# A change to a kernel

A Trainium2 kernel in raw Bass. Each change is traced through the code before it is run; then its result is given, and at the end why.

## The inputs

From the reference program:

~~~python
D_MODEL = 1024
BATCH = 1
SEQ = 256
DEPTH = 1
HEAD_DIM = 64
N_HEADS_MIX = D_MODEL // HEAD_DIM
N_FOX = N_HEADS_MIX // 2
N_MOBA = N_HEADS_MIX - N_FOX
FOX_W = N_FOX * HEAD_DIM
MOBA_W = N_MOBA * HEAD_DIM
IN_COLS = 3 * FOX_W + N_FOX + 3 * MOBA_W
FOX_Q_BLOCK = 128
MOBA_BLOCK = 256
MOBA_TOPK = 3
MOBA_Q_CHUNK = 16
N_BUCKETS = 32
MAX_DISTANCE = 128
N_MEM = 256
N_CROSS_HEADS = 4
CROSS_HEAD_DIM = D_MODEL // N_CROSS_HEADS
N_EXPERTS = 32
TOP_K = 4
D_EXPERT = D_MODEL
SWIGLU_LIMIT = 7.0
SWIGLU_ALPHA = 1.702
EXPERT_BLOCK = 128
DEEPNORM_ALPHA = (2 * DEPTH) ** 0.25
DEEPNORM_BETA = (8 * DEPTH) ** -0.25
LN_EPS = 1e-5
kernel_name = "fox_moba_hymba_deepnorm_moe"
_drawn_inputs = setup_inputs
def setup_inputs(seed: int = 0) -> dict:
    key = jax.random.key(seed)
    ks = jax.random.split(key, 24)
    D, L, F, E = D_MODEL, DEPTH, D_EXPERT, N_EXPERTS
    beta = DEEPNORM_BETA
    def nrm(k, shape, scale):
        return jax.random.normal(k, shape, jnp.float32) * scale
    col_scale = jnp.concatenate([
        jnp.ones((2 * FOX_W,), jnp.float32), jnp.full((FOX_W,), beta, jnp.float32),
        jnp.ones((N_FOX + 2 * MOBA_W,), jnp.float32), jnp.full((MOBA_W,), beta, jnp.float32)])
    return {
        "x": nrm(ks[0], (BATCH, SEQ, D), 1.0),
        "mem": nrm(ks[1], (BATCH, N_MEM, D), 1.0),
        "w_in": nrm(ks[2], (L, D, IN_COLS), D ** -0.5) * col_scale,
        "b_forget": 3.0 + nrm(ks[3], (L, N_FOX), 1.0),
        "w_mix_out": nrm(ks[4], (L, D, D), beta * D ** -0.5),
        "rel_bias": nrm(ks[5], (N_BUCKETS, N_MOBA), 0.5),
        "ln1_g": 1.0 + nrm(ks[6], (L, D), 0.02),
        "ln1_b": nrm(ks[7], (L, D), 0.02),
        "w_cq": nrm(ks[8], (L, D, D), D ** -0.5),
        "w_ck": nrm(ks[9], (L, D, D), D ** -0.5),
        "w_cv": nrm(ks[10], (L, D, D), beta * D ** -0.5),
        "w_co": nrm(ks[11], (L, D, D), beta * D ** -0.5),
        "ln2_g": 1.0 + nrm(ks[12], (L, D), 0.02),
        "ln2_b": nrm(ks[13], (L, D), 0.02),
        "w_router": nrm(ks[14], (L, D, E), D ** -0.5),
        "b_router": nrm(ks[15], (L, E), 0.01),
        "w_gate_up": nrm(ks[16], (L, E, D, 2 * F), beta * D ** -0.5),
        "b_gate_up": nrm(ks[17], (L, E, 2 * F), 0.01),
        "w_down": nrm(ks[18], (L, E, F, D), beta * F ** -0.5),
        "b_down": nrm(ks[19], (L, E, D), 0.01),
        "ln3_g": 1.0 + nrm(ks[20], (L, D), 0.02),
        "ln3_b": nrm(ks[21], (L, D), 0.02),
    }
def setup_inputs(seed=0):
    import zlib
    import numpy as np
    out = dict(_drawn_inputs(seed))
    spreads = {}
    factors = {'rel_bias': 2.713,
     'b_router': 20.811,
     'b_gate_up': 26.391,
     'b_down': 8.0,
     'ln3_g': 8.725,
     'ln3_b': 8.12}
    for name, (base, spread) in spreads.items():
        noise = np.random.default_rng([zlib.crc32(name.encode()), seed]).standard_normal(out[name].shape)
        drawn = base * np.exp(spread * noise) if base else spread * noise
        out[name] = __import__('jax').numpy.asarray(drawn.astype(out[name].dtype))
    for name, factor in factors.items():
        out[name] = (out[name] * factor).astype(out[name].dtype)
    return out
~~~

## The kernel

This version passes the check below. Parts that the changes do not touch are left out, as marked.

~~~python
import math
from contextlib import ExitStack
import numpy as np
import concourse.bass as bass
from concourse import mybir
P = 128
D = 1024
T = 256
TT = T // P
KD = D // P
HD = 64
NFOX = 8
# ... lines 13 to 16 left out
NMEM = 256
NCH = 4
CHD = D // NCH
NE = 32
# ... lines 21 to 27 left out
HALF = 512
CAP = 64
NBUCKETS, MAXDIST = 32, 128
XB = T // CAP - 1
NQ = NE * XB
# ... lines 33 to 39 left out
C_SEL = C_STR + P
C_MASK = C_SEL + P
# ... lines 42 to 49 left out
NCONST = C_HM + P
# ... lines 51 to 54 left out
CH = 6
GUC = 4
GUJ = KD // GUC
DNJ = KD // (CH - GUC)
# ... lines 59 to 101 left out
def prefix_jobs():
# ... lines 103 to 118 left out
    for what, *n in CROSS:
# ... lines 120 to 123 left out
        order += ([("cqk", s)] if s < NCH else []) + ([("cpt", s - 1)] if 0 <= s - 1 < NCH else [])
        order += [("co", s - 2)] if 0 <= s - 2 < NCH else []
    order += [("gw", 0)]
    jobs = {name: (n % 8, n // 8) for n, name in enumerate(order)}
# ... lines 128 to 132 left out
def hybrid_layer(nc, x, mem, w_in, b_forget, w_mix_out, rel_bias, ln1_g, ln1_b, w_cq, w_ck, w_cv, w_co,
                 ln2_g, ln2_b, w_router, b_router, w_gate_up, b_gate_up, w_down, b_down, ln3_g, ln3_b,
# ... lines 135 to 141 left out
    with ctx:
        ctx.enter_context(nc.allow_non_contiguous_dma("rows of weights, skewed and broadcast rows"))
        def sb(name, shape, dt=f32):
            return ctx.enter_context(nc.sbuf_tensor(name, shape, dt))
# ... lines 146 to 148 left out
        K = sb("K", [P, NCONST])
        x_nat = sb("x_nat", [P, TT, D])
        reg_a = sb("reg_a", [P, 2048])
        reg_bc = sb("reg_bc", [P, 2, KD, T])
        reg_b, reg_c = reg_bc[:, 0, :, :], reg_bc[:, 1, :, :]
# ... lines 154 to 161 stand in the diff
        lncol = sb("lncol", [P, 4, KD])
        wf = sb("wf", [P, KD, NFOX])
        bf = sb("bf", [NFOX, 1])
        rel1 = sb("rel1", [NBUCKETS + 1, NMOBA])
        c8 = sb("c8", [P, 3 * P])
        ccol = sb("ccol", [P, TT, NFOX])
        negmax = sb("negmax", [P, NH + NCH, TT])
        psums = sb("psums", [P, NH + NCH, TT])
        rsums = sb("rsums", [P, NH + NCH, TT])
        stats = sb("stats", [P, 3, TT, 2, 6])
        mv = sb("mv", [P, 3, TT, 2])
        rstd = sb("rstd", [P, 3, TT, 2])
        wr = sb("wr", [P, KD, NE])
# ... lines 175 to 188 left out
        rsb = PT[:, 0, TT * TOPK * NE:HALF].rearrange("p (t c) -> p t c", t=TT)
        gbw = NCt[:, :, :].rearrange("p a b -> p (a b)")[:, 0:512].rearrange("p (s k e) -> p s k e", s=2, k=KD)
# ... lines 191 to 195 left out
        cand = sb("cand", [NQ, 4])
        Pq = sb("Pq", [NQ, MAXX])
        ctl = sb("ctl", [1, MAXX + 1], i32)
        lng = [reg_a[:, 0:1024], x_nat[:, 0, :], x_nat[:, 0, :]]
# ... lines 200 to 211 stand in the diff
        mem_nat = reg_a[:, :].rearrange("p (t d) -> p t d", t=2)
        x2 = mem_nat
        y3 = mem_nat
        qT = reg_q[:, 0:2048].rearrange("p (i t) -> p i t", i=NPAIR)
        probsT = [PT[:, 0, 0:3 * P], PT[:, 1, 0:3 * P], NCt[:, 0, :], NCt[:, 1, :]]
        kT = reg_k[:, :].rearrange("p (i t) -> p i t", i=NH // 2)
# ... lines 218 to 235 stand in the diff
        gate_ps, up_ps, xy_ps, tr_ps = bank[0], bank[1], bank[2], bank[3]
        acc = [[bank[4], bank[5]], [bank[6], bank[7]]]
        t5_dram = nc.dram_tensor("t5_rows", (NMOBA, 3 * P), f32).ap()
        filled = [sem(f"filled{b}") for b in range(8)]
# ... lines 240 to 251 left out
        bdn_in = sem("bdn_in")
# ... lines 253 to 272 left out
        gained2_dve = sem("gained2_dve")
        x2_pool, x2_dve = sem("x2_pool"), sem("x2_dve")
# ... lines 275 to 283 left out
        moe_zeroed = sem("moe_zeroed")
# ... lines 285 to 291 left out
        gu_done, gu_read = sem("gu_done"), sem("gu_read")
        g_ready, sig_ready, gs_ready, h_ready = sem("g_ready"), sem("sig_ready"), sem("gs_ready"), sem("h_ready")
# ... lines 294 to 304 left out
        def wait_filled(eng, name):
            b, n = JOB[name]
            eng.wait_ge(filled[b], n + 1)
# ... lines 308 to 310 left out
        def B(name):
            return bank[JOB[name][0]]
# ... lines 313 to 316 left out
        def group_tile(g):
            s = GROUPS.index(g) % GSLOTS
            return ring[:, s, :].rearrange("p (k n) -> p k n", n=HALF)
# ... lines 320 to 325 left out
        def group_source(g):
# ... lines 327 to 329 left out
            else:
                w = {"ck": w_ck, "cv": w_cv, "wo": w_mix_out, "cq": w_cq, "co": w_co}[g[:2]][0]
                w = w[:, int(g[2]) * HALF:(int(g[2]) + 1) * HALF]
            return w.rearrange("(k p) n -> p k n", p=P)
        def chunk_source(e, c):
            if c < GUC:
                w = w_gate_up[0][bass.ds(e, 1), c * GUJ * P:(c + 1) * GUJ * P, :]
                return w.rearrange("o (p j) n -> p (o j) n", p=P)
            w = w_down[0][bass.ds(e, 1), (c - GUC) * DNJ * P:(c - GUC + 1) * DNJ * P, :]
# ... lines 339 to 345 stand in the diff
                return rows_of(ring[:, c, :], c)
            if e == 1 and c < NEARLY:
                return rows_of(early[c], c)
            return rows_of(ring[:, (c - NEARLY) % CH, :], c)
        block = ctx.enter_context(nc.Block())
        @block.sync
        def _(sp):
            def load_small(g):
                if g == "qf":
                    sp.dma_start(K[:, 0:P], consts[:, 0:P]).then_inc(ident_in, 16)
                    for tt in range(TT):
                        sp.dma_start(x_nat[:, tt, :], x[0, tt * P:(tt + 1) * P, :]).then_inc(x_in, 16)
                    sp.dma_start(wf[:, :, :], w_in[0][:, 3 * FW:3 * FW + NFOX].rearrange("(k p) n -> p k n", p=P)).then_inc(wf_in, 16)
                    sp.dma_start(bf[:, :], b_forget[0].rearrange("(h o) -> h o", o=1)).then_inc(wf_in, 16)
                elif g == "kf":
                    sp.dma_start(K[:, P:NCONST], consts[:, P:NCONST]).then_inc(const_in, 16)
                    sp.wait_ge(rel_one, 1)
                    sp.dma_start(rel1[0:NBUCKETS, :], rel_bias).then_inc(rel_in, 16)
                elif g == "vf":
                    sp.dma_start(mem_nat, mem[0].rearrange("(t p) d -> p t d", p=P)).then_inc(mem_in, 16)
                elif g == "vm":
                    for i, v in enumerate((ln1_g, ln1_b, ln2_g, ln2_b)):
                        sp.dma_start(lncol[:, i, :], v[0].rearrange("(k p) -> p k", p=P)).then_inc(lncol_in, 16)
                    sp.dma_start(wr[:, :, :], w_router[0].rearrange("(k p) n -> p k n", p=P)).then_inc(router_in, 16)
                    sp.dma_start(brow[:, :], b_router.to_broadcast([P, NE])).then_inc(router_in, 16)
            for n, g in enumerate(GROUPS):
                load_small(g)
                if n >= GSLOTS:
                    wait_filled(sp, (GROUPS[n - GSLOTS], 1))
                sp.dma_start(group_tile(g), group_source(g)).then_inc(group_in[n % GSLOTS], 16)
            def load_chunk(e, c, fixed=None):
                sp.dma_start(chunk_tile(c, fixed), chunk_source(e, c)).then_inc(chunk_in[c], 16)
            def wait_used(c, n):
                if c == GUC - 1:
                    sp.wait_ge(gu_done, n)
                elif c == CH - 1:
                    sp.wait_ge(y_done, n)
                else:
                    counted = c + 1 if c < GUC else c
                    sp.wait_ge(chunks_used, n * (CH - 2) + (counted - (CH - 2)))
# ... lines 386 to 392 stand in the diff
                load_chunk(0, GROUPS.index(g) % GSLOTS, 0)
            for c in range(NEARLY, CH):
                wait_used(c - NEARLY, 1)
                sp.wait_ge(chunk_in[c], 16)
                load_chunk(1, c)
            for c in range(CH):
                if c < NEARLY:
                    wait_used(c - NEARLY + CH, 1)
                    sp.wait_ge(chunk_in[c], 32)
# ... lines 402 to 404 left out
            with sp.Fori(3, NE) as n:
# ... lines 406 to 408 left out
            sp.wait_ge(tables_ready, 1)
            pairs = sp.value_load(ctl[0:1, MAXX:MAXX + 1], min_val=0, max_val=MAXX // 2)
            with sp.If(pairs > 0):
                with sp.Fori(0, pairs * 2) as m:
                    e = sp.value_load(ctl[0:1, bass.ds(m, 1)], min_val=0, max_val=NE - 1)
# ... lines 414 to 416 left out
            for tt in range(TT):
                for half in range(2):
                    cols = slice(half * HALF, (half + 1) * HALF)
                    sp.wait_ge(biased, TT * tt + half + 1)
                    sp.dma_start(out[0, tt * P:(tt + 1) * P, cols], y3[:, tt, cols]).then_inc(stored, 16)
            sp.wait_ge(stored, 16 * TT * 2)
        @block.gpsimd
        def _(pool):
# ... lines 425 to 428 left out
            def normalise(h, wid):
                pool.wait_ge(rsum_ready, h + 1)
                for tt, (a, b) in enumerate(wid):
                    last = nc.gpsimd.tensor_scalar(L[:, h % 4, a:b], L[:, h % 4, a:b],
                                                   rsums[:, h, tt:tt + 1], None, ALU.mult)
                last.then_inc(probs_ready, 1)
            def gain_and_bias(i, dst, tag):
                pool.wait_ge(ln_in[i], 32)
                for tt in range(TT):
                    wait_filled(pool, (tag, tt, 1))
                    nc.gpsimd.tensor_tensor(dst[:, tt, :], dst[:, tt, :], lng[i], ALU.mult).then_inc(gained, 1)
                    pool.wait_ge(gained, TT * i + tt + 1)
                    nc.gpsimd.tensor_tensor(dst[:, tt, :], dst[:, tt, :], lnb[i], ALU.add).then_inc(ln_out, 1)
            for h in range(NH):
                normalise(h, [(0, P), (P, 3 * P)])
            gain_and_bias(0, x1, "x1T")
            pool.wait_ge(lncol_in, 64)
            pool.wait_ge(router_in, 32)
            for i in range(2):
                last = nc.gpsimd.tensor_tensor(gbw[:, i, :, :], wr[:, :, :],
                                               lncol[:, 2 + i, :].rearrange("p (k e) -> p k e", e=1).to_broadcast([P, KD, NE]),
                                               ALU.mult)
# ... lines 451 to 465 stand in the diff
            def chain(ins):
                steps[0] += 1
                ins.then_inc(act_step, 1)
                act.wait_ge(act_step, steps[0])
            def load_ln(i, g, b):
                act.dma_start(lng[i], g.to_broadcast([P, D])).then_inc(ln_in[i], 16)
                act.dma_start(lnb[i], b.to_broadcast([P, D])).then_inc(ln_in[i], 16)
            def copy(name, dst, src=None, scale=1.0):
                wait_filled(act, name)
                evac(nc.scalar.activation(dst, B(name)[:, :] if src is None else src, ACT.Copy, scale=scale), name)
            def two(name):
                return B(name)[:, :].rearrange("p (a t) -> p a t", a=2)
            for j in (0, 2):
                copy(("xT", j), reg_b[:, 2 * j:2 * j + 2, :], B(("xT", j))[:, :].rearrange("p (a t) -> p a t", a=2))
# ... lines 480 to 482 left out
            copy(("qf", 0), qT[:, 0:2, :], two(("qf", 0)), HD ** -0.5)
            copy(("qf", 1), qT[:, 2:4, :], two(("qf", 1)), HD ** -0.5)
            copy(("t5", 0), t5row, B(("t5", 0))[0:NMOBA, 0:3 * P])
            wait_evacuated(act, ("t5", 0))
            act.dma_start(t5_dram, t5row).then_inc(t5_stored, 16)
            for j in (0, 2):
                copy(("mT", j), reg_c[:, 2 * j:2 * j + 2, :], B(("mT", j))[:, :].rearrange("p (a t) -> p a t", a=2))
# ... lines 490 to 492 left out
            copy(("vf", 0), reg_v[:, 0, 0:HALF])
            def evac_projection(g, j):
                if g == "qm":
                    copy((g, j), qT[:, 4 + 2 * j:6 + 2 * j, :], two((g, j)), HD ** -0.5)
                elif (g, j) == ("vm", 0):
                    copy((g, j), reg_v[:, 0, HALF:D])
                elif g[:2] == "cv":
                    c = int(g[2]) * HALF
                    copy((g, j), vc[:, j, c:c + HALF])
                elif g[:2] == "cq" and j == 0:
                    i = 4 * int(g[2])
                    copy((g, j), qcT[:, i:i + 2, :], B((g, j))[:, :].rearrange("p (a t) -> p a t", a=2), CHD ** -0.5)
            def exps(h, wid, src=None):
                act.wait_ge(logits_max, h + 1)
                for tt, (a, b) in enumerate(wid):
# ... lines 508 to 511 left out
            for what, *n in MIXER:
                if what == "p":
                    if n[0] == "cv1":
                        nc.scalar.activation(warm[:, 0:1], K[:, C_EPS:C_EPS + 1], ACT.Sqrt)
# ... lines 516 to 519 left out
                if 0 <= s - 1 < NPAIR:
                    for h in (2 * (s - 1), 2 * (s - 1) + 1):
                        copy(("pt", h), probsT[h % 4], B(("pt", h))[:, 0:3 * P])
                if 0 <= s - 2 < NPAIR:
                    i = s - 2
                    copy(("o", i), oT[:, i, :], B(("o", i))[:, 0:T])
# ... lines 526 to 530 left out
            def std(i, tt):
                act.wait_ge(var_ready, TT * i + tt + 1)
                nc.scalar.activation(rstd[:, i, tt, 0:1], mv[:, i, tt, 1:2], ACT.Sqrt,
                                     bias=K[:, C_EPS:C_EPS + 1]).then_inc(std_ready, 1)
# ... lines 535 to 548 left out
            for what, *n in CROSS:
# ... lines 550 to 553 left out
                if s < NCH:
                    evac(exps(NH + s, [(0, 256), (256, 512)], B(("cqk", s))), ("cqk", s))
                if 0 <= s - 1 < NCH:
                    h = s - 1
                    if h >= 2:
                        wait_filled(act, ("co", h - 2))
                    copy(("cpt", h), PT[:, h % 2, :])
                if 0 <= s - 2 < NCH:
                    h = s - 2
                    copy(("co", h), ocT[:, 2 * h:2 * h + 2, :], B(("co", h))[:, :].rearrange("p (a t) -> p a t", a=2))
# ... lines 564 to 573 stand in the diff
                nc.scalar.activation(x2[:, tt, cols], x1[:, tt, cols], ACT.Identity, scale=rstd[:, 1, tt, 1:2],
                                     bias=nmr[:, tt:tt + 1]).then_inc(xn_ready, 1)
            def four(name):
                return B(name)[:, :].rearrange("p (k t) -> p k t", k=4)
# ... lines 578 to 587 stand in the diff
                last = nc.scalar.activation(E[:, tt, :], lg[:, tt, :], ACT.Exp, bias=ntop[:, tt:tt + 1])
            last.then_inc(gexp_ready, 1)
            nc.scalar.activation(warm[:, 3:4], K[:, C_EPS:C_EPS + 1], ACT.Sigmoid)
            def evac_xgT(half, m):
                act.wait_ge((xgTa_done, xgTb_done)[half], m)
                nc.scalar.activation(xgT[:, 4 * half:4 * half + 4, :],
                                     (xy_ps, tr_ps)[half][:, :].rearrange("p (k c) -> p k c", k=4),
# ... lines 595 to 597 left out
            def pair(p, last=False):
                for i in range(2):
                    act.wait_ge(g_ready, p * 2 + (i + 1))
                    nc.scalar.activation(sig, gbuf, ACT.Sigmoid, scale=SW_ALPHA).then_inc(sig_ready, 1)
                    if i == 0:
                        act.wait_ge(sgT_done, p + 1)
                        nc.scalar.activation(SgT[:, :, :], xy_ps[:, :].rearrange("p (i t) -> p i t", i=2),
                                             ACT.Copy).then_inc(sgT_sb, 1)
                    elif not last:
                        evac_xgT(1, p + 2)
                        evac_xgT(0, p + 2)
# ... lines 609 to 614 stand in the diff
            pair(NE // 2 - 1, last=True)
            act.wait_ge(tables_ready, 1)
            extra = act.value_load(ctl[0:1, MAXX:MAXX + 1], min_val=0, max_val=MAXX // 2)
            with act.If(extra > 0):
                evac_xgT(1, NE // 2 + 1)
# ... lines 620 to 622 left out
            nc.scalar.activation(warm[:, 4:5], K[:, C_EPS:C_EPS + 1], ACT.Sqrt)
            std(2, 0)
            act.wait_ge(tile_done, 2)
            for half in range(2):
                last = nc.scalar.activation(y3[:, 1, half * HALF:(half + 1) * HALF], acc[1][half][:, :], ACT.Identity,
                                            accum_out=sums3[:, half:half + 1])
            chain(last)
            chain(nc.scalar.activation(sums3[:, 2:3], sums3[:, 0:1], ACT.Copy, scale=-1.0 / D))
            nc.scalar.activation(sums3[:, 3:4], sums3[:, 1:2], ACT.Identity, scale=-1.0 / D,
                                 bias=sums3[:, 2:3]).then_inc(mean_ready, 1)
            act.wait_ge(mean_ready, 1)
            for half in range(2):
                last = nc.scalar.activation(y3[:, 1, half * HALF:(half + 1) * HALF], acc[1][half][:, :], ACT.Square,
                                            bias=sums3[:, 3:4], accum_out=sums3[:, 4 + half:5 + half])
            chain(last)
            chain(nc.scalar.activation(mv[:, 2, 1, 0:1], sums3[:, 4:5], ACT.Identity, scale=1.0 / D,
                                       bias=K[:, C_EPS:C_EPS + 1]))
            nc.scalar.activation(rstd[:, 2, 1, 0:1], sums3[:, 5:6], ACT.Sqrt, scale=1.0 / D,
                                 bias=mv[:, 2, 1, 0:1]).then_inc(std_ready, 1)
        @block.vector
        def _(dve):
# ... lines 644 to 648 left out
            def copy(name, dst, src=None):
                wait_filled(dve, name)
                evac(nc.vector.tensor_copy(dst, B(name)[:, :] if src is None else src), name)
# ... lines 652 to 654 left out
            for j in (1, 3):
                copy(("xT", j), reg_b[:, 2 * j:2 * j + 2, :], two(("xT", j)))
            wait_filled(dve, ("f", 0))
            dve.wait_ge(wf_in, 32)
            evac(nc.vector.tensor_scalar(fz[:, 0, :], B(("f", 0))[0:NFOX, 0:T], bf[:, 0:1], None, ALU.add), ("f", 0))
            wait_evacuated(dve, ("f", 0))
            nc.vector.scalar_tensor_tensor(out=fz[:, 1, :], in0=fz[:, 0, :], scalar=-1.0, in1=fz[:, 0, :],
                                           op0=ALU.mult, op1=ALU.max).then_inc(fz_ready, 1)
# ... lines 663 to 729 left out
            def residual_half(i, src, dst, name, tt, half):
                wait_filled(dve, name)
                cols = slice(half * HALF, (half + 1) * HALF)
# ... lines 733 to 736 left out
            def variance(i, tt):
                nc.vector.bn_aggr(mv[:, i, tt, :], stats[:, i, tt, :, :].rearrange("p a b -> p (a b)")).then_inc(var_ready, 1)
# ... lines 739 to 742 left out
            def residual(i, src, dst, groups, tag):
                for tt in range(TT):
# ... lines 745 to 749 left out
                    for half in range(2):
                        cols = slice(half * HALF, (half + 1) * HALF)
                        nc.vector.tensor_scalar(dst[:, tt, cols], dst[:, tt, cols], mv[:, i, tt, 0:1], rstd[:, i, tt, 1:2],
                                                ALU.subtract, ALU.mult).then_inc(xhat_ready, 1)
                dve.wait_ge(lncol_in, 64)
                for tt in range(TT):
                    name = (tag, tt, 1)
                    wait_filled(dve, name)
                    for k in range(4):
                        last = nc.vector.tensor_scalar(reg_b[:, 4 + k, tt * P:(tt + 1) * P], B(name)[:, k * P:(k + 1) * P],
                                                       lncol[:, 2 * i, 4 + k:5 + k], lncol[:, 2 * i + 1, 4 + k:5 + k],
                                                       ALU.mult, ALU.add)
                    evac(last, name)
            wait_filled(dve, ("o", NH // 2 - 1))
            residual(0, x_nat, x1, ("wo0", "wo1"), "x1T")
            dve.wait_ge(zeroed, 1)
            nc.vector.tensor_copy(SEL[:, 0:NE], K[:, C_STK:C_STK + NE])
            for what, *item in CROSS:
# ... lines 768 to 771 left out
                if 1 <= h <= NCH:
                    wait_evacuated(dve, ("cqk", h - 1))
                    nc.vector.reciprocal(rsums[:, NH + h - 1, :], psums[:, NH + h - 1, :]).then_inc(rsum_ready, 1)
                if h < NCH:
                    name = ("cqk", h)
# ... lines 777 to 780 left out
            nc.vector.tensor_reduce(out=gsum2[:, :, :], in_=gbw[:, :, :, :].rearrange("p s k e -> p s e k"), op=ALU.add,
# ... lines 782 to 786 left out
            evac(nc.vector.tensor_tensor(brow[:, :], B(name)[:, NE:2 * NE], brow[:, :], ALU.add), name)
            wait_evacuated(dve, name)
            def scaled(tt):
                inverse_std(1, tt)
                chain(nc.vector.tensor_scalar(nmr[:, tt:tt + 1], mv[:, 1, tt, 0:1], rstd[:, 1, tt, 1:2], -1.0,
                                              ALU.mult, ALU.mult))
                nc.vector.scalar_tensor_tensor(out=lgb[:, tt, :], in0=gcol[:, :], scalar=nmr[:, tt:tt + 1], in1=brow[:, :],
# ... lines 794 to 800 stand in the diff
                name = ("router", tt)
                wait_filled(dve, name)
                dve.wait_ge(nmr_ready, tt + 1)
                evac(nc.vector.scalar_tensor_tensor(out=lg[:, tt, :], in0=B(name)[:, 0:NE], scalar=rstd[:, 1, tt, 1:2],
                                                    in1=lgb[:, tt, :], op0=ALU.mult, op1=ALU.add), name)
                wait_evacuated(dve, name)
                chain(nc.vector.max(top[:, tt, :], lg[:, tt, :]))
            def mask(tt):
                chain(nc.vector.max_index(topi[:, tt, :], top[:, tt, :], lg[:, tt, :]))
                chain(nc.vector.tensor_copy(topf[:, tt, :], topi[:, tt, :]))
                io32 = K[:, C_IO32:C_IO32 + NE]
# ... lines 812 to 815 left out
                nc.vector.tensor_reduce(out=M[:, tt, :], in_=eq4[:, tt, :, :].rearrange("p j e -> p e j"), op=ALU.add,
                                        axis=AX).then_inc(mask_ready, 1)
            def ranks(tt):
# ... lines 819 to 821 left out
                evac(nc.vector.tensor_tensor(RK[:, tt, 0:NE], B(name)[:, 0:NE], M[:, tt, :], ALU.mult), name)
                wait_evacuated(dve, name)
            dve.wait_ge(ln_out, TT)
            residual_half(1, x1, x1, ("co0", 0), 0, 0)
            chain(residual_half(1, x1, x1, ("co1", 0), 0, 1))
            variance(1, 0)
            scaled(0)
            residual_half(1, x1, x1, ("co0", 1), 1, 0)
# ... lines 830 to 833 left out
            io64 = K[:, C_IO64:C_IO64 + CAP]
            def places(dst, p, gates, tiles=range(TT)):
                for i in range(2):
                    for tt in tiles:
                        rk = RK[:, tt, bass.ds(p * 2 + i, 1)]
                        if gates:
                            last = nc.vector.tensor_scalar(
                                dst[:, tt, i * P:(i + 1) * P].rearrange("p (h c) -> p h c", h=2),
                                io64.rearrange("p (h c) -> p h c", h=1).to_broadcast([P, 2, CAP]), rk,
                                GT[:, tt, bass.ds(p * 2 + i, 1)], ALU.is_equal, ALU.mult)
# ... lines 844 to 846 left out
            def select(i, step):
                nc.vector.tensor_scalar(bsel[:, i, :], K[:, C_HM:C_HM + P], SEL[:, bass.ds(step, 1)], None,
                                        ALU.mult).then_inc(bsel_ready, 1)
            ranks(0)
            places(S, 0, False, (0,)).then_inc(s_tile0_ready, 1)
            for i in range(2):
                select(i, i)
            chain(residual_half(1, x1, x1, ("co1", 1), 1, 1))
            variance(1, 1)
# ... lines 856 to 873 stand in the diff
                                                      op0=ALU.mult, op1=ALU.mult, accum_out=gsum[:, tt, 0:1])
            chain(last)
            chain(nc.vector.reciprocal(gsum[:, :, 1], gsum[:, :, 0]))
            for tt in range(TT):
                last = nc.vector.tensor_scalar(GT[:, tt, 0:NE], E[:, tt, :], gsum[:, tt, 1:2], None, ALU.mult)
            chain(last)
            def further_blocks():
                dve.wait_ge(tab_done, 1)
                nc.vector.tensor_copy(repT[:, :, :], xy_ps[0:NQ, :].rearrange("p (j t) -> p j t", j=2)).then_inc(tab_sb, 1)
                dve.wait_ge(tab_sb, 1)
                chain(nc.vector.tensor_reduce(out=cand[:, 0:1], in_=repT[:, 0, :], op=ALU.max, axis=AX))
                chain(nc.vector.tensor_scalar(repT[:, 0, :], repT[:, 0, :], K[0:NQ, C_BLK:C_BLK + 1], None, ALU.subtract))
                nc.vector.tensor_scalar(cand[:, 1:2], cand[:, 0:1], K[0:NQ, C_BLK:C_BLK + 1], None, ALU.is_gt).then_inc(cand_ready, 1)
                dve.wait_ge(cand_ready, 1)
                dve.wait_ge(pos_done, 1)
                chain(nc.vector.tensor_copy(cand[:, 2:3], xy_ps[0:NQ, 0:1]))
                nc.vector.tensor_scalar(Pq[:, :], K[0:NQ, C_IO32:C_IO32 + MAXX], cand[:, 2:3], cand[:, 1:2],
                                        ALU.is_equal, ALU.mult).then_inc(pq_ready, 1)
# ... lines 892 to 898 left out
                nc.vector.tensor_scalar(ctl[:, MAXX:MAXX + 1], ov[0:1, 6 * MAXX:6 * MAXX + 1], 0.5, 0.25,
                                        ALU.mult, ALU.add).then_inc(tables_ready, 1)
                dve.wait_ge(tables_ready, 1)
            places(Sg, 0, True).then_inc(sg_ready, 1)
            for b in range(XB):
                nc.vector.tensor_copy(rep[:, 0, :, b * NE:(b + 1) * NE], RK[:, :, 0:NE])
                last = nc.vector.tensor_copy(rep[:, 1, :, b * NE:(b + 1) * NE], GT[:, :, 0:NE])
            last.then_inc(rep_ready, 1)
            def pair(p, with_base=False):
                for i in range(2):
                    n1 = p * 2 + (i + 1)
                    dve.wait_ge(gu_done, n1)
                    nc.vector.tensor_scalar(gbuf, gate_ps[:, :], LIMIT, None, ALU.min).then_inc(g_ready, 1)
                    nc.vector.tensor_scalar(ubuf, up_ps[:, :], LIMIT, -LIMIT, ALU.min, ALU.max).then_inc(gu_read, 1)
# ... lines 913 to 922 stand in the diff
                    if i == 0:
                        places(S, p + 1, False).then_inc(s_ready, 1)
                    else:
                        places(Sg, p + 1, True).then_inc(sg_ready, 1)
                    dve.wait_ge(y_done, n1)
                    nc.vector.tensor_copy(ysb[:, i, :], xy_ps[:, :]).then_inc(y_sb, 1)
# ... lines 929 to 941 left out
            nc.vector.bn_aggr(mv[:, 2, 0, :], stats[:, 2, 0, :, :].rearrange("p a b -> p (a b)")).then_inc(var_ready, 1)
            dve.wait_ge(var_ready, TT * 2 + 1)
            dve.wait_ge(ln_in[2], 32)
            def gain(tt, half, mean, op):
                cols = slice(half * HALF, (half + 1) * HALF)
                nc.vector.scalar_tensor_tensor(out=y3[:, tt, cols], in0=acc[tt][half][:, :], scalar=mean,
                                               in1=lng[2][:, cols], op0=op, op1=ALU.mult).then_inc(gained3, 1)
            def scale_and_bias(tt, half):
                cols = slice(half * HALF, (half + 1) * HALF)
                dve.wait_ge(gained3, TT * tt + half + 1)
                nc.vector.scalar_tensor_tensor(out=y3[:, tt, cols], in0=y3[:, tt, cols], scalar=rstd[:, 2, tt, 1:2],
                                               in1=lnb[2][:, cols], op0=ALU.mult, op1=ALU.add).then_inc(biased, 1)
            for half in range(2):
                gain(0, half, mv[:, 2, 0, 0:1], ALU.subtract)
            dve.wait_ge(std_ready, TT * 2 + 1)
            chain(nc.vector.reciprocal(rstd[:, 2, 0, 1:2], rstd[:, 2, 0, 0:1]))
# ... lines 958 to 961 left out
            chain(nc.vector.reciprocal(rstd[:, 2, 1, 1:2], rstd[:, 2, 1, 0:1]))
            for half in range(2):
                gain(1, half, sums3[:, 3:4], ALU.add)
# ... lines 965 to 967 left out
        def _(pe):
            mm = nc.tensor.matmul
# ... lines 970 to 1119 left out
            for what, *item in CROSS:
# ... lines 1121 to 1128 left out
                if s < NCH:
                    name = ("cqk", s)
# ... lines 1131 to 1133 left out
                    for tt in range(TT):
                        for kk in range(2):
                            last = mm(B(name)[:, tt * NMEM:(tt + 1) * NMEM], qcT[:, 2 * s + kk, tt * P:(tt + 1) * P],
                                      kcT[:, 2 * s + kk, :], start=(kk == 0), stop=(kk == 1))
                    fill(last, name)
                if 0 <= s - 1 < NCH:
# ... lines 1140 to 1143 left out
                    for m in range(2):
                        for tt in range(TT):
                            last = nc.tensor.transpose(B(name)[:, m * T + tt * P:m * T + (tt + 1) * P],
                                                       L[:, h % 4, tt * NMEM + m * P:tt * NMEM + (m + 1) * P], ident)
                    fill(last, name)
                if 0 <= s - 2 < NCH:
                    h = s - 2
                    name = ("co", h)
# ... lines 1152 to 1155 left out
                    for a in range(2):
                        for m in range(2):
                            last = mm(B(name)[:, a * T:(a + 1) * T], vc[:, m, h * CHD + a * P:h * CHD + (a + 1) * P],
                                      PT[:, h % 2, m * T:(m + 1) * T], start=(m == 0), stop=(m == 1))
                    fill(last, name)
            def cross_arrived(k):
                if k % 2 == 0:
                    wait_evacuated(pe, ("co", k // 2))
# ... lines 1164 to 1166 left out
            fill(mm(B(name)[:, 0:2 * NE], one, gsum2[:, :, :].rearrange("p s e -> p (s e)"), start=True, stop=True), name)
            def transpose_residual(tt, half):
                name = ("rT", tt, half)
                wait_bank(pe, name)
                wait_evacuated(pe, ("co" + str(half), tt))
                for j in range(4):
                    k = 4 * half + j
                    last = nc.tensor.transpose(B(name)[:, j * P:(j + 1) * P], x1[:, tt, k * P:(k + 1) * P], ident)
                fill(last, name)
            def router_part(tt, half):
                name = ("rpart", tt)
                if half == 0:
                    wait_bank(pe, name)
# ... lines 1180 to 1186 stand in the diff
            def router(tt):
                name = ("router", tt)
                wait_bank(pe, name)
                wait_evacuated(pe, ("rpart", tt))
                fill(mm(B(name)[:, 0:NE], rsb[:, tt, :], K[:, C_STK:C_STK + NE], start=True, stop=True), name)
            def rank(tt):
                name = ("rank", tt)
                wait_bank(pe, name)
                if tt == 1:
                    mm(B(name)[:, 0:NE], one, M[:, 0, :], start=True, stop=False)
                pe.wait_ge(mask_ready, tt + 1)
                fill(mm(B(name)[:, 0:NE], tri, M[:, tt, :], start=(tt == 0), stop=True), name)
            def gather(half, tiles=range(TT)):
                for tt in tiles:
                    for j in range(4):
                        k = 4 * half + j
                        d = (k // GUJ) * GUJ * P + k % GUJ
                        last = mm((xy_ps, tr_ps)[half][:, j * P:(j + 1) * P], x2[:, tt, d:d + GUJ * (P - 1) + 1:GUJ],
                                  S[:, tt, :], start=(tt == 0 and j == 0), stop=(tt == TT - 1), skip_group_check=True)
                if TT - 1 in tiles:
                    last.then_inc((xgTa_done, xgTb_done)[half], 1)
            tokens_out("co0", 0, ocT, cross_arrived)
            tokens_out("co1", 0, ocT)
            tokens_out("co0", 1, ocT)
            transpose_residual(0, 0)
            transpose_residual(0, 1)
            tokens_out("co1", 1, ocT, between={
# ... lines 1214 to 1221 left out
            pe.wait_ge(x2_pool, 2)
# ... lines 1223 to 1226 left out
            def base(p):
                pe.wait_ge(rep_ready, 1)
                pe.wait_ge(y_sb, p * 2)
                for j in range(2):
                    for tt in range(TT):
                        last = nc.tensor.transpose(xy_ps[0:NQ, j * T + tt * P:j * T + (tt + 1) * P], rep[:, j, tt, :], ident)
# ... lines 1233 to 1238 left out
                mm(xy_ps[0:NQ, 0:1], K[0:NQ, C_STR:C_STR + NQ], cand[:, 1:2], start=True, stop=True).then_inc(pos_done, 1)
                pe.wait_ge(bdn_in, 16)
                pe.wait_ge(tab_sb, 1)
                for tt in range(TT):
                    for half in range(2):
                        mm(acc[tt][half][:, :], repT[:, 1, tt * P:(tt + 1) * P], bdn[0:NQ, half * HALF:(half + 1) * HALF],
                           start=False, stop=False, skip_group_check=True)
                pe.wait_ge(pq_ready, 1)
                for j in range(2):
                    for tt in range(TT):
                        c = (2 * j + tt) * MAXX
                        mm(xy_ps[:, c:c + MAXX], repT[:, j, tt * P:(tt + 1) * P], Pq[:, :], start=True, stop=True)
                mm(xy_ps[:, 4 * MAXX:5 * MAXX], K[0:NQ, C_SEL:C_SEL + P], Pq[:, :], start=True, stop=True)
                mm(xy_ps[0:1, 5 * MAXX:6 * MAXX], K[0:NQ, C_EID:C_EID + 1], Pq[:, :], start=True, stop=True)
                mm(xy_ps[0:1, 6 * MAXX:6 * MAXX + 1], K[0:NQ, C_ONE:C_ONE + 1], cand[:, 1:2],
                   start=True, stop=True).then_inc(over_done, 1)
            def scatter(i, opens=False):
                for tt in range(TT):
                    for half in range(2):
                        rows = slice(half * CAP, (half + 1) * CAP)
                        last = mm(acc[tt][half][:, :], SgT[rows, i, tt * P:(tt + 1) * P], ysb[rows, i, :],
# ... lines 1260 to 1264 left out
            def biases(n, i):
# ... lines 1266 to 1268 left out
                for g, ps in enumerate((gate_ps, up_ps)):
                    rows = slice(g * 2 * NE, (g + 1) * 2 * NE)
                    mm(ps[:, :], bsel[rows, i, :], bgu[rows, :], start=True, stop=False, skip_group_check=True)
            def gate_up(p, i, first):
# ... lines 1273 to 1275 left out
                for k in range(KD):
                    if i == 0 and k == KD // 2:
# ... lines 1278 to 1282 left out
                    for ps, c0 in ((gate_ps, 0), (up_ps, F)):
                        for half in range(2):
                            col = c0 + half * HALF
                            last = mm(ps[half * CAP:(half + 1) * CAP, :], xgT[:, k, i * CAP:(i + 1) * CAP],
                                      w[:, j, col:col + HALF], start=False, stop=(k == KD - 1), skip_group_check=True)
                    if j == GUJ - 1 and k < KD - 1:
                        last.then_inc(chunks_used, 1)
                last.then_inc(gu_done, 1)
# ... lines 1291 to 1297 stand in the diff
                    c, j = GUC + k // DNJ, k % DNJ
                    if j == 0:
                        pe.wait_ge(chunk_in[c], (p * 2 + i) * 16 + 16)
                    w = chunk_tile(c, i if first else None)
                    a = (k % 4) * P + (k // 4) * CAP
                    for half in range(2):
                        last = mm(xy_ps[half * CAP:(half + 1) * CAP, :], hT[:, a:a + CAP],
                                  w[:, j, half * HALF:(half + 1) * HALF], start=(k == 0), stop=(k == KD - 1))
                    if j == DNJ - 1 and k < KD - 1:
                        last.then_inc(chunks_used, 1)
                if k == KD - 1:
                    last.then_inc(y_done, 1)
            def pair(p, first=False, with_base=False, last=False):
# ... lines 1311 to 1318 left out
                for i in range(2):
                    for tt in range(TT):
                        done = nc.tensor.transpose(xy_ps[:, i * T + tt * P:i * T + (tt + 1) * P],
                                                   Sg[:, tt, i * P:(i + 1) * P], ident)
# ... lines 1323 to 1328 left out
                down(p, 0, range(KD), first)
# ... lines 1330 to 1343 left out
                down(p, 1, range(KD), first)
            wait_evacuated(pe, ("rT", 0, 1))
            wait_evacuated(pe, ("rpart", 0))
            pe.wait_ge(bgu_in, 64)
            biases(0, 0)
            rank(1)
# ... lines 1350 to 1356 stand in the diff
            pair(0, first=True)
            with pe.Fori(1, BASE_PAIR) as p:
                pair(p)
            pair(BASE_PAIR, with_base=True)
# ... lines 1361 to 1377 left out
INS = ["x", "mem", "w_in", "b_forget", "w_mix_out", "rel_bias", "ln1_g", "ln1_b", "w_cq", "w_ck", "w_cv", "w_co",
       "ln2_g", "ln2_b", "w_router", "b_router", "w_gate_up", "b_gate_up", "w_down", "b_down", "ln3_g", "ln3_b"]
def kernel(**inputs):
# ... lines 1381 to 1386 left out
    out = nc.dram_tensor("out", (1, T, D), mybir.dt.float32, kind="ExternalOutput").ap()
# ... lines 1388 to 1390 left out
~~~

## The check

Each version is built for the chip and then run in the instruction-level simulator with its race detector on. The run must end, and the outputs must be finite and agree with the reference within bounds. A version can fail by a data race, a semaphore race, a deadlock, NaN or inf, wrong values, a read of memory that it has not written, or a refusal by the build. The simulator fills memory that was never written with NaN and refuses most reads of bytes that still belong to an earlier tile.

## Change 1, to the kernel above

~~~diff
--- before.py
+++ after.py
@@ -154,8 +154,9 @@
         reg_q = sb("reg_q", [P, 4096])
         reg_k = sb("reg_k", [P, 2048])
         reg_v = sb("reg_v", [P, TT, D])
-        kcT = sb("kcT", [P, KD, NMEM])
-        vc = sb("vc", [P, 2, D])
+        reg_kv = sb("reg_kv", [P, 4096])
+        kcT = reg_kv[:, 0:2048].rearrange("p (k m) -> p k m", k=KD)
+        vc = reg_kv[:, 2048:4096].rearrange("p (t d) -> p t d", t=2)
         L = sb("L", [P, 4, 512])
         PT = sb("PT", [P, 2, 512])
         NCt = sb("NCt", [P, 2, 3 * P])
@@ -200,12 +201,13 @@
         lnb = [reg_a[:, 1024:2048], x_nat[:, 1, :], x_nat[:, 1, :]]
         t5row = L[0:NMOBA, 0, 0:3 * P]
         after = L[:, :, :].rearrange("p a b -> p (a b)")
-        rep = after[:, 0:384].rearrange("p (j t q) -> p j t q", j=2, t=TT)
-        repT = after[0:NQ, 384:896].rearrange("p (j t) -> p j t", j=2)
-        S = after[:, 896:1152].rearrange("p (t c) -> p t c", t=TT)
+        flat_v = reg_v[:, :, :].rearrange("p t d -> p (t d)")
+        rep = K[:, C_MASK:C_MASK + 384].rearrange("p (j t q) -> p j t q", j=2, t=TT)
+        repT = flat_v[0:NQ, 1536:2048].rearrange("p (j t) -> p j t", j=2)
+        S = after[:, 1024:1280].rearrange("p (t c) -> p t c", t=TT)
         Sg = reg_k[:, 512:1024].rearrange("p (t c) -> p t c", t=TT)
         SgT = reg_k[:, 0:512].rearrange("p (i t) -> p i t", i=2)
-        bsel = after[:, 1664:1920].rearrange("p (i c) -> p i c", i=2)
+        bsel = after[:, 1280:1536].rearrange("p (i c) -> p i c", i=2)
         fz = PT[0:NFOX, :, :].rearrange("p a b -> p (a b)").rearrange("p (i t) -> p i t", i=4)
         t5t = reg_a[:, :].rearrange("p (h s) -> p h s", h=NMOBA)
         t5rev = t5t[:, :, ::-1]
@@ -218,18 +220,16 @@
         qcT = reg_q[:, 0:2048].rearrange("p (i t) -> p i t", i=KD)
         xgT = PT[:, :, :].rearrange("p a b -> p (a b)").rearrange("p (k c) -> p k c", k=KD)
         hT = NCt[:, :, :].rearrange("p a b -> p (a b)")[:, 0:512]
-        bgu = kcT[:, 0:2, :].rearrange("p k m -> p (k m)")
-        bdn = vc[:, 0, :]
+        bgu = after[:, 1536:2048]
+        bdn = after[:, 0:1024]
         memT = reg_c
         ocT = reg_k[:, :].rearrange("p (k t) -> p k t", k=KD)
         oT = reg_q[:, 2048:4096].rearrange("p (k t) -> p k t", k=KD)
-        ysb = vc[:, 1, :].rearrange("p (i n) -> p i n", i=2)
-        rT = [kcT[:, 4:8, :].rearrange("p k (h t) -> p (k h) t", h=2), vc[:, 1, :].rearrange("p (k t) -> p k t", k=KD)]
+        ysb = flat_v[:, 512:1536].rearrange("p (i n) -> p i n", i=2)
+        rT = after[:, 0:1024].rearrange("p (k t) -> p k t", k=KD)
         gbuf = reg_k[:, 1024:1536]
         ubuf = reg_k[:, 1536:2048]
         sig = reg_v[:, 0, 0:512]
-        gs = reg_v[:, 0, 512:1024]
-        hbuf = reg_v[:, 1, 0:512]
         x1 = reg_v
         ident = K[:, C_ID:C_ID + P]
         bank = [ctx.enter_context(nc.psum_tensor(f"bank{b}", [P, HALF], f32)) for b in range(8)]
@@ -339,7 +339,7 @@
             return w.rearrange("o (p j) n -> p (o j) n", p=P)
         def rows_of(flat, c):
             return flat.rearrange("p (j n) -> p j n", j=GUJ if c < GUC else DNJ)
-        early = [reg_q[:, :], reg_bc[:, :, :, :].rearrange("p a k t -> p (a k t)")]
+        early = [reg_q[:, :], reg_bc[:, :, :, :].rearrange("p a k t -> p (a k t)"), reg_kv[:, :]]
         NEARLY = len(early)
         def chunk_tile(c, e=None):
             if e == 0:
@@ -386,7 +386,7 @@
             for g in ("wo1", "cq0", "cq1", "cv1", "co0", "co1"):
                 if g == "co0":
                     for c in range(NEARLY):
-                        wait_filled(sp, ("cqk", NCH - 1))
+                        wait_filled(sp, ("cqk" if c < 2 else "co", NCH - 1))
                         sp.wait_ge(chunk_in[c], 16)
                         sp.dma_start(chunk_tile(c, 1), chunk_source(1, c)).then_inc(chunk_in[c], 16)
                 wait_filled(sp, (g, 1))
@@ -451,15 +451,15 @@
             last.then_inc(gw_ready, 1)
             for h in range(NH, NH + NCH):
                 normalise(h, [(0, 256), (256, 512)])
-            wait_filled(pool, ("co", NCH - 1))
-            nc.gpsimd.memset(bdn, 0.0).then_inc(moe_zeroed, 1)
             pool.wait_ge(ln_in[1], 32)
-            for n, (tt, half) in enumerate(((0, 0), (0, 1), (1, 1))):
+            for n, (tt, half) in enumerate(((0, 0), (0, 1))):
                 cols = slice(half * HALF, (half + 1) * HALF)
                 pool.wait_ge(xn_ready, n + 1)
                 nc.gpsimd.tensor_tensor(x2[:, tt, cols], x2[:, tt, cols], lng[1][:, cols], ALU.mult).then_inc(gained2, 1)
                 pool.wait_ge(gained2, n + 1)
                 nc.gpsimd.tensor_tensor(x2[:, tt, cols], x2[:, tt, cols], lnb[1][:, cols], ALU.add).then_inc(x2_pool, 1)
+            pool.wait_ge(gu_done, 1)
+            nc.gpsimd.memset(bdn, 0.0).then_inc(moe_zeroed, 1)
         @block.scalar
         def _(act):
             steps = [0]
@@ -564,10 +564,8 @@
             act.wait_ge(ln_out, TT)
             load_ln(1, ln2_g, ln2_b)
             nc.scalar.activation(warm[:, 1:2], K[:, C_EPS:C_EPS + 1], ACT.Sqrt)
-            act.wait_ge(moe_zeroed, 1)
             for r in range(4):
                 act.dma_start(bgu[r * NE:(r + 1) * NE, :], b_gate_up[0][:, r * HALF:(r + 1) * HALF]).then_inc(bgu_in, 16)
-            act.dma_start(bdn[0:NE, :], b_down[0]).then_inc(bdn_in, 16)
             def normalise(tt, half):
                 cols = slice(half * HALF, (half + 1) * HALF)
                 act.wait_ge(nmr_ready, tt + 1)
@@ -578,10 +576,9 @@
             std(1, 0)
             for half in range(2):
                 normalise(0, half)
-            copy(("rT", 0, 0), rT[0][:, 0:4, :], four(("rT", 0, 0)))
-            copy(("rT", 1, 0), rT[1][:, 0:4, :], four(("rT", 1, 0)))
+            copy(("rT", 0, 0), rT[:, 0:4, :], four(("rT", 0, 0)))
+            copy(("rT", 1, 0), rT[:, 0:4, :], four(("rT", 1, 0)))
             std(1, 1)
-            normalise(1, 1)
             nc.scalar.activation(warm[:, 2:3], K[:, C_EPS:C_EPS + 1], ACT.Exp)
             act.wait_ge(ntop_ready, 1)
             for tt in range(TT):
@@ -609,6 +606,8 @@
                     act.wait_ge(hT_done, p * 2 + (i + 1))
                     nc.scalar.activation(hT, tr_ps[:, :], ACT.Copy).then_inc(hT_sb, 1)
             pair(0)
+            act.wait_ge(moe_zeroed, 1)
+            act.dma_start(bdn[0:NE, :], b_down[0]).then_inc(bdn_in, 16)
             load_ln(2, ln3_g, ln3_b)
             with act.Fori(1, NE // 2 - 1) as p:
                 pair(p)
@@ -794,7 +793,7 @@
                                                op0=ALU.mult, op1=ALU.add).then_inc(nmr_ready, 1)
             def rT_copy(tt):
                 name = ("rT", tt, 1)
-                copy(name, rT[tt][:, 4:8, :], B(name)[:, :].rearrange("p (k t) -> p k t", k=4))
+                copy(name, rT[:, 4:8, :], B(name)[:, :].rearrange("p (k t) -> p k t", k=4))
             def rpart_copy(tt):
                 copy(("rpart", tt), rsb[:, tt, :], B(("rpart", tt))[:, 0:P])
             def logits(tt):
@@ -856,18 +855,25 @@
             rT_copy(1)
             scaled(1)
             rpart_copy(1)
-            cols = slice(0, HALF)
+            def gain2(half):
+                cols = slice(half * HALF, (half + 1) * HALF)
+                nc.vector.scalar_tensor_tensor(out=x2[:, 1, cols], in0=x1[:, 1, cols], scalar=mv[:, 1, 1, 0:1],
+                                               in1=lng[1][:, cols], op0=ALU.subtract, op1=ALU.mult).then_inc(gained2_dve, 1)
+            def scale_and_bias2(half):
+                cols = slice(half * HALF, (half + 1) * HALF)
+                dve.wait_ge(gained2_dve, half + 1)
+                nc.vector.scalar_tensor_tensor(out=x2[:, 1, cols], in0=x2[:, 1, cols], scalar=rstd[:, 1, 1, 1:2],
+                                               in1=lnb[1][:, cols], op0=ALU.mult, op1=ALU.add).then_inc(x2_dve, 1)
             dve.wait_ge(ln_in[1], 32)
-            nc.vector.scalar_tensor_tensor(out=x2[:, 1, cols], in0=x1[:, 1, cols], scalar=mv[:, 1, 1, 0:1],
-                                           in1=lng[1][:, cols], op0=ALU.subtract, op1=ALU.mult).then_inc(gained2_dve, 1)
+            gain2(0)
             logits(1)
             nc.vector.tensor_scalar(ntop[:, :], top[:, :, 0], -1.0, None, ALU.mult).then_inc(ntop_ready, 1)
             mask(1)
-            dve.wait_ge(gained2_dve, 1)
-            nc.vector.scalar_tensor_tensor(out=x2[:, 1, cols], in0=x2[:, 1, cols], scalar=rstd[:, 1, 1, 1:2],
-                                           in1=lnb[1][:, cols], op0=ALU.mult, op1=ALU.add).then_inc(x2_dve, 1)
+            scale_and_bias2(0)
             ranks(1)
             places(S, 0, False, (1,)).then_inc(s_ready, 1)
+            gain2(1)
+            scale_and_bias2(1)
             dve.wait_ge(gexp_ready, 1)
             for tt in range(TT):
                 last = nc.vector.scalar_tensor_tensor(out=E[:, tt, :], in0=E[:, tt, :], scalar=1.0, in1=M[:, tt, :],
@@ -913,10 +919,10 @@
                     select(i, p * 2 + (i + 2))
                     dve.wait_ge(sig_ready, n1)
                     dve.wait_ge(g_ready, n1)
-                    nc.vector.tensor_tensor(gs, gbuf, sig, ALU.mult).then_inc(gs_ready, 1)
+                    nc.vector.tensor_tensor(gbuf, gbuf, sig, ALU.mult).then_inc(gs_ready, 1)
                     dve.wait_ge(gs_ready, n1)
                     dve.wait_ge(gu_read, n1)
-                    nc.vector.scalar_tensor_tensor(out=hbuf, in0=ubuf, scalar=1.0, in1=gs,
+                    nc.vector.scalar_tensor_tensor(out=ubuf, in0=ubuf, scalar=1.0, in1=gbuf,
                                                    op0=ALU.add, op1=ALU.mult).then_inc(h_ready, 1)
                     if with_base and i == 0:
                         further_blocks()
@@ -1180,7 +1186,7 @@
                 wait_evacuated(pe, ("rT", tt, half))
                 for j in range(4):
                     k = 4 * half + j
-                    last = mm(B(name)[j * NE:(j + 1) * NE, 0:P], gbw[:, 0, k, :], rT[tt][:, k, :],
+                    last = mm(B(name)[j * NE:(j + 1) * NE, 0:P], gbw[:, 0, k, :], rT[:, k, :],
                               start=(half == 0), stop=(half == 1), skip_group_check=True)
                 if half == 1:
                     fill(last, name)
@@ -1291,7 +1297,7 @@
             def transpose_h(n1):
                 pe.wait_ge(h_ready, n1)
                 for j in range(4):
-                    last = nc.tensor.transpose(tr_ps[:, j * P:(j + 1) * P], hbuf[:, j:j + DNJ * (P - 1) + 1:DNJ], ident)
+                    last = nc.tensor.transpose(tr_ps[:, j * P:(j + 1) * P], ubuf[:, j:j + DNJ * (P - 1) + 1:DNJ], ident)
                 last.then_inc(hT_done, 1)
             def down(p, i, ks, first):
                 for k in ks:
@@ -1350,7 +1356,7 @@
             pe.wait_ge(s_ready, 1)
             pe.wait_ge(x2_dve, 1)
             gather(0, (1,))
-            pe.wait_ge(x2_pool, 3)
+            pe.wait_ge(x2_dve, 2)
             gather(1, (1,))
             for b in range(8):
                 pe.wait_ge(evacuated[b], USES[b])
~~~

### Trace

**Step 1. The diff, hunk by hunk.**
- Buffers: `kcT` and `vc` become halves of `reg_kv` (4096 floats per partition).
- Aliases: `rep` moves onto `K[:, C_MASK:C_MASK + 384]`, `repT` onto `flat_v` 1536:2048, and `S` and `bsel` within `L`.
- Aliases, continued: `bgu` goes to `L` 1536:2048, `bdn` and a single `rT` to `L` 0:1024, `ysb` to `flat_v` 512:1536. `gs` and `hbuf` go.
- `early` gains `reg_kv`, so `NEARLY` goes from 2 to 3.
- Sync: the early loads at `g == "co0"` wait on `("co", NCH - 1)` for c = 2.
- Pool: three x2 quarters become two, and the `bdn` memset moves behind `gu_done >= 1`.
- Scalar: the `moe_zeroed` wait and `bdn` load move after `pair(0)`, both `rT` copies use one buffer, `normalise(1, 1)` goes.
- Vector: `gain2` and `scale_and_bias2` run for both halves; the swiglu works in place in `gbuf` and `ubuf`.
- Tensor: `rT[:, k, :]`, `ubuf` transposes, `x2_dve >= 2` in place of `x2_pool >= 3`.

**Step 2. `L` aliases.** `L` holds 2048 floats: `bdn`/`rT` 0:1024, `S` 1024:1280, `bsel` 1280:1536, `bgu` 1536:2048. There is no overlap except `bdn` with `rT`.
- Could the `bgu` DMA overtake cross head 3's use of `L[:, 3, :]`? Scalar runs `copy(("cpt", h), ...)` for h = 3 first, and that waits for PE's transposes of that row. The removed `moe_zeroed` wait is not needed for these bytes.
- The `bdn` memset follows `gu_done >= 1`. The first gate-up comes after the router of both tiles on PE, and matmuls complete in program order (the Trainium skill, TensorE page). The later DMA waits `moe_zeroed`.

**Step 3. Single `rT`.** Tile 1 overwrites what `router_part(0, half)` reads.
- Half 1 is written by Vector in `rT_copy(1)`, after `ranks(0)`, which needs tile 0's logits and so `rpart` 0. Ordered.
- Half 0 is written by Scalar on `filled` of `("rT", 1, 0)`. Whether that transpose follows `router_part(0, 0)` on PE is decided in the lines left out at 1214 to 1221, so it stays undecided.

**Step 4. `rep`, `repT`, `ysb`.** `rep` needs 2·2·96 = 384 columns. What lies in `K` from `C_MASK` for 384 columns is set in left-out lines. `repT` takes `x1[:, 1, 512:1024]`, whose last Vector reader `gain2(1)` comes earlier on the same engine, with many semaphore waits between. `ysb[0]` takes `x1[:, 0, 512:1024]`; Scalar's last read there raises `xn_ready`, Pool waits for it and raises `x2_pool`, and `pe.wait_ge(x2_pool, 2)` precedes the first `y_done`.

**Step 5. x2 of tile 1.** `gain2(0)` raises `gained2_dve` to 1 and `gain2(1)` to 2; the waits are `half + 1`. `x2_dve` reaches 1, then 2, matching PE's waits. (x − mean)·g, then ·rstd + b, is the same layer norm. `lng[1]` and `lnb[1]` are covered by `ln_in[1] >= 32`, and their reuse by `load_ln(2, ...)` follows `pair(0)`.

**Step 6. In-place swiglu.** Is `gbuf` overwritten while Scalar reads it for the sigmoid? `dve.wait_ge(sig_ready, n1)` stands before the multiply. Is `ubuf` rewritten before PE transposes it? Vector waits `y_done, n1` before the next trip, and that needs `hT`, made from those transposes. Closed.

**Step 7. Ring slots with `NEARLY` = 3.** Expert 1's chunks 3, 4, 5 go to ring slots 0, 1, 2 after `wait_used(0..2, 1)`: `chunks_used` 1·4 + (1 − 4) = 1, then 2, then 3. Expert 2's chunks 0, 1, 2 go to slots (c − 3) % 6 = 3, 4, 5 after expert 0's chunks 3, 4, 5: `gu_done` 1, `chunks_used` 4, `y_done` 1. The counts fit.

**Step 8. The early loads on Sync, run by hand.** The loop is `for g in ("wo1", "cq0", "cq1", "cv1", "co0", "co1")`; every trip ends with `wait_filled(sp, (g, 1))` and `load_chunk(0, GROUPS.index(g) % GSLOTS, 0)`. Thus expert 0's chunk c is loaded when the last group in ring slot c has been consumed.
- At `g == "co0"`, before that trip's own load, Sync does for each c in 0..NEARLY−1: `sp.wait_ge(chunk_in[c], 16)`, then the DMA of expert 1's chunk c. By then only the four slots of `wo1`, `cq0`, `cq1`, `cv1` have received an expert 0 chunk.
- Question: is slot 2 among those four? Group names are `qf kf vf qm km vm` (six, each 512 columns) and two halves each of `ck cv wo cq co` (ten): 16 groups. Six trips must load chunks 0 to 5, so `GSLOTS` is 6 and the six named groups are indices 10 to 15, with slots 4, 5, 0, 1, 2, 3.
- `co0` and `co1` are consumed last, in `tokens_out`. If they are also last in `GROUPS`, they take 14 and 15, slots 2 and 3. The list itself is left out; the tuple's order agrees with this, and so does the old loop, which touched only chunks 0 and 1, the slots of indices 12 and 13.

**Step 9. What follows for c = 2.** c = 0 and 1 pass. For c = 2, the `("co", 3)` fill arrives, since it is the cross-head output and needs no `co0` expert load. Then Sync waits for `chunk_in[2] >= 16`. The only increments of `chunk_in[2]` come from `load_chunk(0, 2, 0)` and later loads, all on Sync itself. With slot 2 belonging to `co0`, that load stands after this wait in the same queue. Sync never moves; PE then waits for ever on `chunk_in` for expert 0's chunk 2. The `group_in` loads of `co0` and `co1` are earlier in the queue, so PE gets as far as the experts.

**Step 10. Could the order of `GROUPS` save it?** Slot 2 would need index 14 to be one of `wo1`, `cq0`, `cq1`, `cv1`, with an output-projection group loaded ahead of some weights used before it. Possible, though against the order of use.

**Step 11. Weighing.** Aliases and semaphore counts otherwise hold where visible; half 0 of `rT` and the extent of the mask in `K` remain open. The strongest finding is the self-wait of Sync on `chunk_in[2]`, certain on every schedule if `co0` owns slot 2. The forecast is that the version hangs.

Verdict before the run: it deadlocks (chance of passing: 20 in 100).

### Result

The version deadlocked.

~~~text
DeadlockException: Deadlock detected!
simulate(): machine quiescent with 50 timeline(s) still parked — deadlock:
  core 0 I-109: parked on SemWait { wait: SyncWait { sync_type: semaphore, id: 176, ant_name: Some("chunk_in2"), wait_mode: sem_ge_imm, wait_value: Some(16), wait_reg: None }, receive_overhead_ns: 0 }
  core 0 I-1101: parked on SemWait { wait: SyncWait { sync_type: semaphore, id: 188, ant_name: Some("gu_done"), wait_mode: sem_ge_reg, wait_value: None, wait_reg: Some("DVE_tmp_1098") }, receive_overhead_ns: 7 }
  core 0 I-2412: parked on SemWait { wait: SyncWait { sync_type: semaphore, id: 176, ant_name: Some("chunk_in2"), wait_mode: sem_ge_imm, wait_value: Some(16), wait_reg: None }, receive_overhead_ns: 29 }
[cut]
~~~

## Trying a fix

Step 9 found this: I-109, likely Sync, is parked at `chunk_in2` >= 16 before its own `load_chunk(0, 2, 0)`; I-2412 waits for the same count. Expert 1's chunk 2 must come after that load; placing it behind the whole loop needs no guess about `GROUPS`.

~~~diff
--- before.py
+++ after.py
@@ -386,10 +386,14 @@
             for g in ("wo1", "cq0", "cq1", "cv1", "co0", "co1"):
                 if g == "co0":
-                    for c in range(NEARLY):
-                        wait_filled(sp, ("cqk" if c < 2 else "co", NCH - 1))
+                    for c in range(2):
+                        wait_filled(sp, ("cqk", NCH - 1))
                         sp.wait_ge(chunk_in[c], 16)
                         sp.dma_start(chunk_tile(c, 1), chunk_source(1, c)).then_inc(chunk_in[c], 16)
                 wait_filled(sp, (g, 1))
                 load_chunk(0, GROUPS.index(g) % GSLOTS, 0)
+            for c in range(2, NEARLY):
+                wait_filled(sp, ("co", NCH - 1))
+                sp.wait_ge(chunk_in[c], 16)
+                sp.dma_start(chunk_tile(c, 1), chunk_source(1, c)).then_inc(chunk_in[c], 16)
             for c in range(NEARLY, CH):
                 wait_used(c - NEARLY, 1)
~~~

All six of expert 0's loads are queued before the wait on `chunk_in[2]`, so it can be met. The `("co", NCH - 1)` wait still guards `reg_kv`, and the increments of `chunk_in[2]` keep their order. No count or buffer changes. The hang may have hidden another fault: half 0 of the single `rT` and the columns of `K` under `rep` rest on left-out lines. A pass is likely, not certain. Chance of passing: 82 in 100.

The patched version passed the check.

The run confirms that Sync passes the wait and the version meets the check in the simulator; it was not run on a chip. The patch cures the fault: the load of chunk 2 still waits for the same counts, and its wait now stands behind the load that raises `chunk_in[2]`. If `co0` owns slot 2, it could also stand right after that trip's `load_chunk`; if `co1` owns it, that place would hang again. It does not settle whether `co0` or `co1` owns slot 2.

## Why change 1 failed

The deciding rule comes from the code: an in-order queue cannot pass a wait whose count needs an increment that the same queue issues later. Before the change `early` had two entries, so the prefetch loop stopped at chunk 1, and expert 0's chunks 0 and 1 had been loaded in earlier trips. The third entry took away that protection. A chip would hang as well (not run).

The trace in hindsight. The forecast was right, by the real cause. Step 9 decided it, on step 8's slot count: indices 10 to 15 modulo 6 give 4, 5, 0, 1, 2, 3, which recounts correctly.

Steps 8 and 9 inferred `GSLOTS` and the order of `GROUPS`, whose lines are left out. The deadlock and the patched version's pass bear out that chunk 2 is in none of the four earlier trips, which closes step 10's doubt. They do not tell `co0` from `co1`, and either one brings the hang.

Steps 3 and 4 left open the half 0 `rT` overwrite and what `K` holds from `C_MASK`. The patched version keeps those lines and passes, which settles them for the simulator only.

To carry over. When a change raises a count that bounds a prefetch loop, list for each new index which instructions raise the semaphore to the count it waits for, and check that none of them is issued later on the same queue or waits for something that is.
